# A change to a kernel

A Trainium2 kernel in raw Bass. Each change is traced through the code before it is run; then its result is given, and at the end why.

## The inputs

From the reference program:

~~~python
D_MODEL = 1024
BATCH = 1
SEQ = 256
DEPTH = 1
MEM_LEN = 256
HEAD_DIM = 64
LRU_WIDTH = D_MODEL // 2
LRU_BLOCKS = 8
LRU_BLOCK_W = LRU_WIDTH // LRU_BLOCKS
CONV_W = 4
LRU_C = 8.0
MOBA_HEADS = 4
MOBA_WIDTH = MOBA_HEADS * HEAD_DIM
MOBA_BLOCK = 256
MOBA_TOPK = 3
Q_CHUNK = 128
MEM_HEADS = 4
MEM_WIDTH = MEM_HEADS * HEAD_DIM
MIX_WIDTH = LRU_WIDTH + MOBA_WIDTH + MEM_WIDTH
IN_WIDTH = 2 * LRU_WIDTH + 3 * MOBA_WIDTH + MEM_WIDTH
D_FF = ((8 * D_MODEL // 3 + 127) // 128) * 128
NORM_EPS = 1e-6
DEPTH_2 = 2
CHUNK = 64
Q_BLOCK = 128
EPS = 1e-6
MAX_OFFSET = 4096
HG_HEADS = 4
HG_DK = 128
HG_DV = 128
HG_WIDTH = HG_HEADS * HG_DV
MLA_HEADS = 8
MLA_NOPE = 64
MLA_ROPE = 32
MLA_V = 64
MLA_Q_LORA = 384
MLA_KV_LORA = 256
MLA_DQK = MLA_NOPE + MLA_ROPE
MLA_WIDTH = MLA_HEADS * MLA_V
ROPE_BASE = 10000.0
N_EXPERTS = 16
N_GROUPS = 4
EXPERTS_PER_GROUP = N_EXPERTS // N_GROUPS
TOPK_GROUPS = 1
TOP_K = 2
D_EXPERT = 512
IN_COLS = int(sum(IN_SIZES))
_drawn_inputs = setup_inputs
def setup_inputs(seed=0):
    out = dict(first_inputs(seed))
    for name, value in second_inputs(seed + 1).items():
        if name != "x":
            out[name + "_2"] = value
    return out
def setup_inputs(seed=0):
    import zlib
    import numpy as np
    out = dict(_drawn_inputs(seed))
    spreads = {}
    factors = {'ffn1_norm': 3.167,
     'mix_norm': 4.784,
     'mem_norm': 8.0,
     'lru_a_b': 27.211,
     'lru_x_b': 21.348,
     'moba_q_norm': 6.528,
     'moba_k_norm': 4.124,
     'mem_q_norm': 5.165,
     'mem_k_norm': 8.0,
     'ffn2_norm': 3.191,
     'norm1_g_2': 4.068,
     'hg_lb_logits_2': 4.631,
     'hg_norm_g_2': 29.069,
     'q_norm_g_2': 21.704,
     'kv_norm_g_2': 19.268,
     'final_g_2': 8.724,
     'lru_conv_b': 3.359,
     'norm2_g_2': 8.0,
     'router_bias_2': 8.0}
    for name, (base, spread) in spreads.items():
        noise = np.random.default_rng([zlib.crc32(name.encode()), seed]).standard_normal(out[name].shape)
        drawn = base * np.exp(spread * noise) if base else spread * noise
        out[name] = __import__('jax').numpy.asarray(drawn.astype(out[name].dtype))
    for name, factor in factors.items():
        out[name] = (out[name] * factor).astype(out[name].dtype)
    return out
~~~

## The kernel

This version passes the check below. Parts that the changes do not touch are left out, as marked.

~~~python
from contextlib import ExitStack
import numpy as np
import concourse.bass as bass
from concourse import mybir
F32 = mybir.dt.float32
F32R = mybir.dt.float32r
I32 = mybir.dt.int32
U8 = mybir.dt.uint8
ALU = mybir.AluOpType
ACT = mybir.ActivationFunctionType
AX = mybir.AxisListType
P = 128
SEQ = 256
T = SEQ // P
D = 1024
KC = D // P
# ... lines 17 to 19 left out
LC = LW // P
LRU_C = 8.0
DFF = 2816
LAYERS = 2
HGH, DK = 4, 128
QL, KVL, ROPE, NOPE, MV = 384, 256, 32, 64, 64
MH = 8
DQK = NOPE + ROPE
NE, NG, EPG, DE = 16, 4, 4, 512
CHUNK = 64
FB = 256
RING = 6
TILE = 2048
# ... lines 33 to 43 left out
HALF, QUART = P // 2, P // 4
WIDE = (3, 6, 9, 12)
NARROW = tuple(p for p in range(1, NE) if p not in WIDE)
QUARTER = (2, 5, 8, 11, 14, 15)
# ... lines 48 to 53 stand in the diff
    off = {"gate": 0, "up": 1}[kind]
    return off if c == 0 else 3 * c - 1 + off
def build(nc, a):
    ctx = ExitStack()
    with ctx:
        def sb(name, shape, dt=F32):
            return ctx.enter_context(nc.sbuf_tensor("sb_" + name, shape, dt))
        def sem(name):
            return ctx.enter_context(nc.semaphore(name))
        bank = [ctx.enter_context(nc.psum_tensor(f"bank{i}", [P, 512], F32)) for i in range(8)]
# ... lines 64 to 69 stand in the diff
        small_a = sb("small_a", [P, 2, 512])
        small_b_at = nc.sbuf_base
# ... lines 72 to 84 left out
        lbc = sb("lbc", [P, 8, HGH])
# ... lines 86 to 92 left out
        ranks = sb("ranks", [P, 3, NE])
        rank = ranks[:, 0, :]
        router = sb("router", [P, KC, 32])
        rbias = sb("rbias", [P, NE])
        fits = sb("fits", [P, 8], I32)
        by_slot = sb("by_slot", [P, 8])
        w_slot = by_slot[:, 0:1]
# ... lines 100 to 104 left out
        def view(at, *shape):
            n = int(np.prod(shape))
            assert at + n <= ARENA, (at, shape)
            v = arena[:, at:at + n]
            if len(shape) == 2:
                v = v.rearrange("p (a b) -> p a b", b=shape[1])
            if len(shape) == 3:
                v = v.rearrange("p (a b c) -> p a b c", b=shape[1], c=shape[2])
            if len(shape) == 4:
                v = v.rearrange("p (a b c d) -> p a b c d", b=shape[1], c=shape[2], d=shape[3])
            return v
        def rounded(name, at, *shape):
            assert at + int(np.prod(shape)) <= ARENA
            return nc.alloc_sbuf_tensor_at("sb_" + name, [P, *shape], F32R, offset=arena_at + 4 * at)
        def over(name, at, *shape):
            return nc.alloc_sbuf_tensor_at("sb_" + name, [P, *shape], F32R, offset=at)
        w_hi = rounded("w_hi", 10240, 2, TILE)
        w_lo = over("w_lo", ring_at, RING, TILE)
        hT_hi = over("hT_hi", hT_at, KC, SEQ)
# ... lines 124 to 147 left out
        xl = view(19456, LC, SEQ + 4)
# ... lines 149 to 151 left out
        lt = view(2048, LC, SEQ)
        lt2 = view(3072, LC, SEQ)
        gel = view(5120, LC, SEQ)
# ... lines 155 to 207 left out
        key = view(7424, NE)
# ... lines 209 to 216 left out
        moe_hi = rounded("moe_hi", 10240, 3, TILE)
# ... lines 218 to 224 left out
        posT = rounded("posT", 18432, SEQ)
        pos_bc = view(18688, NE, SEQ)
        pick = rounded("pick", 22784, T, PICKS)
        rt = dist[:, :, :].rearrange("p t (a b) -> p (t a) b", b=T * NE)
        slot_no = view(24064, T * NE)
        before = view(24096, P)
        slot_row = view(24224, PICKS)
        pick_own = view(24224, T, P)
        off_f = view(24880, 2, NE)
# ... lines 234 to 240 stand in the diff
            return P if e in WIDE else QUART if e in QUARTER else HALF
# ... lines 242 to 248 left out
        rows, row_loads = {}, []
        def param(tile, name, ap, n):
            at = sum(v[2] for v in rows.values() if v[0] == tile)
# ... lines 252 to 278 left out
        def col(name, i=0, n=1):
            tile, at, _ = rows[name]
            return pcol[:, tile, at + i:at + i + n]
        stream, place, total = [], {}, 0
# ... lines 283 to 314 left out
        for l in range(LAYERS):
# ... lines 316 to 336 left out
            expert_tiles(f"moe.{l}", in_rows(a["w_gate_2"][l]), in_rows(a["w_up_2"][l]), by_expert(a["w_down_2"][l]))
        class Signals(dict):
            def __missing__(self, name):
# ... lines 340 to 362 stand in the diff
                return FIRST.index(kind)
            if e == 1 and kind in FIRST[0:4]:
                return 6 + FIRST.index(kind)
            if kind in ("d0", "d1"):
                return 6 * NE - 2 + ("d0", "d1").index(kind) if e == NE - 1 else 10 + 6 * (e - 1) + ORDER.index(kind)
            return 10 + 6 * (e - 2) + ORDER.index(kind)
        def wide_tile(kind, e):
            return 6 * WIDE.index(e) + FIRST.index(kind)
        def ring_tile(buf, pos, kind):
            w = buf[:, pos % buf.shape[1], :]
            return w.rearrange("p (k n) -> p k n", n=kind)
# ... lines 374 to 390 left out
        def _(sp):
            sp.dma_start(x[:, :, :], a["x"][0].rearrange("(t p) d -> p t d", p=P)).then_inc(s["x_in"], 16)
            sp.wait_ge(s["zeroed"], 1)
# ... lines 394 to 404 stand in the diff
                    sp.dma_start(prow[heads_row + r:heads_row + r + 1, 1, half * HD:(half + 1) * HD],
                                 a[name]).then_inc(s["rows_in_hw"], 16)
            for l in range(LAYERS):
                sp.dma_start(abrow[0:48, l, :], a["ada_b_2"][l].rearrange("(r c) -> r c", c=P)).then_inc(s["rows_in_hw"], 16)
            for entry in stream:
# ... lines 410 to 413 left out
                if len(entry) == 4:
                    _, gate, up, down = entry
# ... lines 416 to 419 left out
                    load(pos + 1, half(gate, 0, 0))
                    load(pos + 2, half(gate, 0, 1))
# ... lines 422 to 428 stand in the diff
                        load(pos + tile_of("g0", p), half(gate, e, 0), i, STEP)
                        load(pos + tile_of("g1", p), half(gate, e, 1), i, STEP)
                        load(pos + tile_of("u1", p), half(up, e, 1), i, STEP)
                    def down_up(p, e, e_before, i=0):
                        load(pos + tile_of("u0", p), half(up, e, 0), i, STEP)
# ... lines 434 to 442 stand in the diff
                        third = expert_at(3, i)
# ... lines 444 to 453 left out
                _, n, gate, up, down = entry
                layer = ("ffn1", "ffn2").index(entry[0])
                ada_w = a["ada_w_2"][layer].rearrange("(k p) n -> p k n", p=P)
                def ada_load(g, j, i=0):
# ... lines 458 to 466 left out
                    dst = ada_in[:, j % 2, 0:src.shape[1] * src.shape[2]].rearrange("p (k n) -> p k n", n=src.shape[2])
                    sp.dma_start(dst, src).then_inc(ada_full[j % 2], 16)
                def step(i, c, first=False):
# ... lines 470 to 494 left out
        def _(pool):
            done = [0]
            def link(ins):
                done[0] += 1
                ins.then_inc(s["pool_chain"], 1)
                pool.wait_ge(s["pool_chain"], done[0])
# ... lines 501 to 538 left out
            for column, n in ((half_col, HALF), (quarter_col, QUART)):
                for g in range(P // n):
# ... lines 541 to 551 stand in the diff
            upper = []
# ... lines 553 to 566 left out
            for l in range(LAYERS):
                pool.wait_ge(s["x"], 16 + 8 * l)
                pool.iota(slot_row, [[1, PICKS]], base=1, channel_multiplier=0, allow_small_or_imprecise_dtypes=True)
# ... lines 570 to 575 stand in the diff
                pool.wait_ge(s["xn_hi"], l + 1)
                by_row = xn[:, :, :].rearrange("p t (h q k) -> p (t h) k q", h=2, k=4)
                hi, lo = [z[:, :, :].rearrange("p t (h k q) -> p (t h) k q", h=2, k=4) for z in xn_parts]
                pool.tensor_tensor(lo, by_row, hi.bitcast(F32), ALU.subtract).then_inc(s["xn_lo"], 1)
            pool.dma_start(fin, a["final_g_2"].partition_broadcast(P)).then_inc(s["small_loads"], 16)
        @block.scalar
        def _(act):
# ... lines 583 to 597 left out
            def rows(t):
                norms[0] += 1
                act.wait_ge(s["inv"], norms[0])
                c = slice(512, D)
                A(xn[:, t, c], x[:, t, c], ACT.Copy, scale=stat[:, 4, t:t + 1]).then_inc(s["xn_act"], 1)
# ... lines 603 to 619 left out
            def turn(run, dst, scale, bias):
# ... lines 621 to 626 left out
            def every_token(l):
                pos0 = place[f"moe.{l}"]
                def step(e, i=0):
# ... lines 630 to 642 left out
            def turn_parts(run, scale, ks=range(KC)):
                for k in ks:
# ... lines 645 to 647 left out
                    if k % 2:
                        ins.then_inc(s["hT_hi"], 1)
            def turn_parts_biased(run, scale, bias):
                for k in range(KC):
# ... lines 652 to 655 left out
                    if k % 2:
# ... lines 657 to 663 stand in the diff
                    A(mix_hi(name)[:, c], ring[:, pos % RING, c], ACT.Copy).then_inc(s["mix_hi"], 1)
            def ffn_begin(name, halves=(0, 1)):
                pos = place[name]
                act.wait_ge(ring_full[pos % RING], 16 * (pos // RING + 1))
                for half in halves:
                    c = slice(half * TILE // 2, (half + 1) * TILE // 2)
                    A(w_hi[:, 0, c], ring[:, pos % RING, c], ACT.Copy).then_inc(s["w_hi"], 1)
            def ffn(name, n, base, between=None):
                pos0 = place[name]
# ... lines 673 to 681 left out
                    act.wait_ge(tiles_used, RING * i + (pos0 + ffn_pos(n, "gate", c) + 1))
# ... lines 683 to 688 left out
                def step(i, c):
# ... lines 690 to 707 left out
            def sparse(l):
                pos0 = place[f"moe.{l}"]
                def consumed(kind, e, i=0):
# ... lines 711 to 724 stand in the diff
                      bias=modp[:, 0, k:k + 1]).then_inc(s["xg_act"], 1)
                def window(e, i=0):
                    off = act.value_load(order_i[0:1, 1, bass.ds(TURN * i + e, 1)], min_val=0, max_val=T * SEQ)
                    act.wait_ge(s["w_psum"], TURN * i + (NE * l + e))
                    if e in WIDE:
                        A(pick_own, pick[:, :, bass.ds(off, P)].bitcast(F32), ACT.Copy).then_inc(s["pick_own"], 1)
                        A(xw_parts[0][:, :, :], xg[:, :, bass.ds(off, P)], ACT.Copy)
                        A(xw_wide, xg[:, :, bass.ds(off, P)], ACT.Copy).then_inc(s["wide_in"], 1)
# ... lines 733 to 854 left out
# ... lines 855 to 873 stand in the diff
# ... lines 874 to 880 left out
# ... lines 881 to 888 stand in the diff
            A(v2[:, 0], two[2], ACT.Copy).then_inc(s["v_out"], 1)
# ... lines 890 to 892 left out
            for r in range(8):
# ... lines 894 to 914 stand in the diff
# ... lines 915 to 920 left out
            A(mixT[:, 6:8, :], PV_BANK[1][:, :].rearrange("p (a c) -> p a c", a=2), ACT.Copy).then_inc(s["mix_heads"], 1)
# ... lines 922 to 928 stand in the diff
# ... lines 929 to 931 left out
            for l in range(LAYERS):
# ... lines 933 to 994 left out
                for n, L in enumerate(LEVELS):
# ... lines 996 to 1001 left out
                    dst = hf[:, :, :].rearrange("p h s -> p (h s)").rearrange("p (m two c) -> p m two c", two=2, c=L)
# ... lines 1003 to 1071 left out
        @block.tensor
# ... lines 1073 to 1079 stand in the diff
            def turn(ks=range(KC), by_row=False):
# ... lines 1081 to 1085 left out
                for t, k in order:
                    pe.wait_ge(s["xn"], T * (turns[0] - 1) + t + 1 + (turns[0] > 1))
# ... lines 1088 to 1165 left out
            def rows_product(pos, lhs, out, start, stop, i=0, by_quarter=False):
# ... lines 1167 to 1175 left out
                ins.then_inc(tiles_used, 1)
            def every_token(l):
                pos0 = place[f"moe.{l}"]
                def rows(kind, e, out, kh, i=0):
                    at = pos0 + tile_of(kind, e)
                    landed(at, i)
                    w = slot_view(at, 512)
# ... lines 1183 to 1193 stand in the diff
                def gate_up(e, i=0):
                    rows("g0", e, bank[4:6], 0, i)
                    rows("g1", e, bank[4:6], 1, i)
                    rows("u1", e, bank[6:8], 1, i)
                rows("u0", 0, bank[6:8], 0)
                gate_up(0)
# ... lines 1200 to 1210 stand in the diff
                h_parts = (hT_hi, hT_lo)
                hid_parts = (hid_hi, hid_lo)
                def parts(i, q, kind):
                    pe.wait_ge(s["w_lo"], RING * i + (3 * base + q + 1))
                    return ring_tile(w_hi, q, kind), ring_tile(w_lo, pos0 + q, kind)
                def first(i, c, early=False):
# ... lines 1217 to 1259 left out
            def sparse(l):
                pos0 = place[f"moe.{l}"]
                W6 = 6 * len(WIDE)
                def gather():
                    pe.wait_ge(s["routed"], 3 * l + 1)
                    pe.wait_ge(s["xn_hi"], l + 1)
                    pe.wait_ge(s["xn_lo"], l + 1)
# ... lines 1267 to 1270 left out
                        ins.then_inc(s["gathered"], 1)
# ... lines 1272 to 1282 stand in the diff
                            pe.wait_ge(s["narrow_in"], 2 * i + (len(NARROW) * l + NARROW.index(e) + 1))
                        else:
                            pe.wait_ge(s["xg_act"], (KC // 2) * l + 2 * kh + 2)
                            pe.wait_ge(s["xg_dve"], (KC // 2) * l + 2 * kh + 2)
                        w = whole(kind, e, 512, i)
                        m, xw = slots_of(e), input_of(e)
                        for k in range(4):
                            for c in range(P // m):
                                ins = mm(out[c * m:(c + 1) * m, 0:4 * m], xw[:, 4 * kh + k, :],
                                         w[:, k, c * 4 * m:(c + 1) * 4 * m], start=kh == 0 and k == 0, stop=kh == 1 and k == 3)
                        ins.then_inc(tiles_used, 1)
                        return
                    pe.wait_ge(s["wide_lo"], i + (len(WIDE) * l + WIDE.index(e) + 1))
                    w = parts(kind, e, 512, i)
                    for k in range(4):
                        for m, (xp, wp) in enumerate(PARTS):
                            ins = mm(out[:, :], xw_parts[xp][:, 4 * kh + k, 0:P], w[wp][:, k, :],
                                     start=kh == 0 and k == 0 and m == 0, stop=kh == 1 and k == 3 and m == 2)
                    ins.then_inc(tiles_used, 1)
# ... lines 1302 to 1316 left out
                def down(e, i=0):
                    pe.wait_ge(s["m_hid_hi"], TURN * i + (NE * l + e + 1))
                    if e not in WIDE:
                        if e in QUARTER:
                            for kh, kind in enumerate(("d0", "d1")):
                                w = whole(kind, e, 1024, i)
                                for kk in range(2):
                                    for c in range(4):
                                        ins = mm(bank[6][c * QUART:(c + 1) * QUART, 0:SEQ],
                                                 hidT_quarter[:, (2 * kh + kk) * QUART:(2 * kh + kk + 1) * QUART],
                                                 w[:, kk, c * SEQ:(c + 1) * SEQ], start=kh == 0 and kk == 0, stop=kh == 1 and kk == 1)
                                ins.then_inc(tiles_used, 1)
                            return
                        h = hidT_half.rearrange("p (j s) -> p j s", j=2)
                        for kh, kind in enumerate(("d0", "d1")):
                            w = whole(kind, e, 1024, i)
                            for kk in range(2):
                                for c in range(2):
                                    ins = mm(bank[6][c * HALF:(c + 1) * HALF, :], h[:, kk, kh * HALF:(kh + 1) * HALF],
                                             w[:, kk, c * 512:(c + 1) * 512], start=kh == 0 and kk == 0, stop=kh == 1 and kk == 1)
                            ins.then_inc(tiles_used, 1)
                        return
                    pe.wait_ge(s["m_hid_lo"], i + (len(WIDE) * l + WIDE.index(e) + 1))
                    h = [z.rearrange("p (k s) -> p k s", k=4) for z in (hidT_hi, hidT_lo)]
                    for kh, kind in enumerate(("d0", "d1")):
                        w = parts(kind, e, 1024, i)
                        for kk in range(2):
                            for m, (hp, wp) in enumerate(PARTS):
                                for half in range(2):
                                    ins = mm(bank[6 + half][:, :], h[hp][:, 2 * kh + kk, :], w[wp][:, kk, half * 512:(half + 1) * 512],
                                             start=kh == 0 and kk == 0 and m == 0, stop=kh == 1 and kk == 1 and m == 2)
                        ins.then_inc(tiles_used, 1)
# ... lines 1349 to 1391 left out
                def gate_up(e, i=0):
                    pe.wait_ge(s["w_slot"], TURN * i + (NE * l + e + 1))
                    rows("g0", e, bank[4], 0, i)
                    rows("g1", e, bank[4], 1, i)
                    rows("u1", e, bank[5], 1, i)
                def expert(e, i=0):
                    rows("u0", e, bank[5], 0, i)
                    weights(e, i)
                    down(e - 1, i)
                    gate_up(e, i)
                    scatter(e - 1, i)
                    turn_hidden(e, i)
# ... lines 1404 to 1496 left out
            def scores(att):
                for t in range(T):
# ... lines 1499 to 1503 left out
                                     qkT[par * HD:(par + 1) * HD, 2 * att + 1, pair, 0:keys], start=True, stop=True)
# ... lines 1505 to 1516 stand in the diff
                             xb[:, c, :], start=True, stop=True)
# ... lines 1518 to 1532 stand in the diff
            pe.wait_ge(s["att_bank"], 2)
            for h in range(4):
                for t in range(T):
                    for kb in range(T):
                        ins = tr(PT_BANK[1][h][:, kb * SEQ + t * P:kb * SEQ + (t + 1) * P],
# ... lines 1538 to 1544 stand in the diff
            ins.then_inc(s["att_pT"], 1)
# ... lines 1546 to 1787 left out
        def _(v):
            done = [0]
            def link(ins):
                done[0] += 1
                ins.then_inc(s["dve_chain"], 1)
                v.wait_ge(s["dve_chain"], done[0])
# ... lines 1794 to 1904 left out
            def ffn(name, n, base, between=(), behind=KC):
                pos0 = place[name]
                def split(i, q):
                    for half in range(2):
                        v.wait_ge(s["w_hi"], 2 * RING * i + (2 * (3 * base + q) + half + 1))
                        c = slice(half * TILE // 2, (half + 1) * TILE // 2)
                        slot = (pos0 + q) % RING
# ... lines 1912 to 1916 left out
                    v.wait_ge(tiles_used, RING * i + (pos0 + ffn_pos(n, "up", c) + 1))
# ... lines 1918 to 1940 left out
                def step(i, c, meanwhile=lambda n: None):
# ... lines 1942 to 1969 left out
# ... lines 1970 to 1980 stand in the diff
                    ts(xg[:, k, 0:2 * SEQ], IN_BANK[k][:, :], modp[:, 1, k:k + 1], modp[:, 0, k:k + 1], M, AD)\
                        .then_inc(s["xg_dve"], 1)
                def wide_input(e, i=0):
                    v.wait_ge(s["wide_in"], i + (len(WIDE) * l + WIDE.index(e) + 1))
                    tt(xw_parts[1][:, :, :], xw_wide, xw_parts[0][:, :, :].bitcast(F32), ALU.subtract).then_inc(s["wide_lo"], 1)
                def weights(e, i=0):
                    v.wait_ge(s["w_psum"], TURN * i + (NE * l + e + 1))
                    cp(w_slot, bank[4][:, 0:1]).then_inc(s["w_slot"], 1)
# ... lines 1989 to 2173 left out
            def taps(j):
# ... lines 2175 to 2182 left out
                else:
# ... lines 2184 to 2190 stand in the diff
            link(tt(lruc[:, 4, :], lruc[:, 3, :], lruc[:, 3, :], M))
# ... lines 2192 to 2196 left out
            link(stt(lruc[:, 5, :], lruc[:, 6, :], 2.0, lruc[:, 7, :], M, AD))
# ... lines 2198 to 2204 stand in the diff
            link(sum_squares(2, 2))
            inverse_root(16, HD, lambda: taps(2), first=16)
# ... lines 2207 to 2223 left out
            for t in range(T):
                v.wait_ge(s["att_s"], t + 1)
                for par in range(2):
                    for pair in range(2):
                        r = 8 + 2 * (2 * pair + par) + t
                        ins = v.tensor_reduce(stat[:, 7, r:r + 1], S_BANK[1][2 * t + par][:, pair * SEQ:(pair + 1) * SEQ], AX.X, ALU.max)
            link(ins)
# ... lines 2231 to 2237 stand in the diff
            ins.then_inc(s["att_p"], 1)
            by_t = att_p[0].rearrange("p (h t) c -> p h t c", t=T)
            neg_top, sums, top, inv_sum = [stat[:, n, 0:8].rearrange("p (h t) -> p h t", t=T) for n in (4, 5, 7, 6)]
            for t in range(T):
# ... lines 2242 to 2248 left out
                v.wait_ge(s["att_bank"], t + 1)
# ... lines 2250 to 2256 stand in the diff
                    ins = ts(by_t[:, h, t, 0:keys], by_t[:, h, t, 0:keys], inv_sum[:, h, t:t + 1], None, M)
            ins.then_inc(s["att_p"], 1)
            v.wait_ge(s["att_pT"], 1)
# ... lines 2260 to 2273 stand in the diff
            link(tt(li[:, :, :], li[:, :, :], lt[:, :, :], M))
            link(v.tensor_tensor_scan(lt_flat, a_flat,
                                      li[:, :, :].rearrange("p c s -> p (c s)"), 0.0, M, AD))
            tt(mixT[:, 0:4, :], lt[:, :, :], gel[:, :, :], M).then_inc(s["mix_step_dve"], 1)
# ... lines 2278 to 2287 left out
            for l in range(LAYERS):
# ... lines 2289 to 2558 left out
                tt(r(15), r(13), mx.unsqueeze(2).broadcast_to([P, T, NE]), M).then_inc(s["combine"], 1)
                v.wait_ge(s["counts"], run)
# ... lines 2561 to 2577 stand in the diff
                link(v.tensor_reduce(own2[:, 1, :], rows3(own), AX.X, AD))
                link(tt(own2[:, 2, :], own2[:, 1, :], own2[:, 0, :], ALU.subtract))
# ... lines 2580 to 2590 left out
                ts(turned_order, ranks[:, 2, :], own_rank, None, ALU.is_equal).then_inc(s["routed"], 1)
                def order_row(src):
                    v.wait_ge(s["pos_turned"], 3 * l + 1)
                    cp(order_i[0:1, :, :].rearrange("p a e -> p (a e)"), src[0:1, 0:2 * NE]).then_inc(s["order"], 1)
                v.wait_ge(s["fits"], run)
                fits_ = v.value_load(fits[0:1, 0:1], min_val=0, max_val=1)
# ... lines 2597 to 2602 stand in the diff
                    cp(combT[:, :], bank[2][0:NE, 0:SEQ]).then_inc(s[f"full_dve.{l}"], 1)
                    v.wait_ge(s[f"full_pe.{l}"], 2)
                    for n in range(4, 8):
# ... lines 2606 to 2612 stand in the diff
                        for name, n in SLOT_COUNTS["v"]:
# ... lines 2614 to 2616 left out
            v.wait_ge(s["xn"], 17)
# ... lines 2618 to 2638 left out
~~~

## The check

Each version is built for the chip and then run in the instruction-level simulator with its race detector on. The run must end, and the outputs must be finite and agree with the reference within bounds. A version can fail by a data race, a semaphore race, a deadlock, NaN or inf, wrong values, a read of memory that it has not written, or a refusal by the build. The simulator fills memory that was never written with NaN and refuses most reads of bytes that still belong to an earlier tile.

## Change 1, to the kernel above

~~~diff
--- before.py
+++ after.py
@@ -48,6 +48,8 @@
 N_HALF = len(NARROW) - len(QUARTER)
 TURN = 3
 STEP = 6 * TURN
+SLOTS = 9
+ROUNDS = STEP // SLOTS
 def ffn_pos(n, kind, c):
     if kind == "down":
         return 3 * n - 1 if c == n - 1 else 3 * c + 4
@@ -64,6 +66,7 @@
         x = sb("x", [P, T, D])
         hT_at = nc.sbuf_base
         hT = sb("hT", [P, KC, SEQ])
+        xn_at = nc.sbuf_base
         xn = sb("xn", [P, T, D])
         ring_at = nc.sbuf_base
         ring = sb("ring", [P, RING, TILE])
@@ -234,7 +237,10 @@
         own = view(24912, T * NE)
         own2 = view(24944, 3, T)
         fin = level_mask[:, :, :].rearrange("p a b -> p (a b)")
-        sel_r = over("sel_r", hT_at, NE, P)
+        sel_r = rounded("sel_r", 10240, NE, P)
+        hT_copy = view(16384, KC, SEQ)
+        more_slots = (view(8192, TILE), xn[:, :, :].rearrange("p t d -> p (t d)"), hT[:, :, :].rearrange("p k s -> p (k s)"))
+        more_lo = (rounded("lo_6", 8192, TILE)[:, :], over("lo_7", xn_at, TILE)[:, :], hT_hi[:, :, :].rearrange("p k s -> p (k s)"))
         hid, hidT_hi, hidT_lo = small_a[:, 1, :], hid_hi[:, 0, :], hid_hi[:, 1, :]
         hidT_half, hidT_quarter = small_b[:, 0, 0:SEQ], small_b[:, 0, 0:P]
         def slots_of(e):
@@ -340,23 +346,52 @@
                 self[name] = sem(name)
                 return self[name]
         s = Signals()
-        ring_full = [sem(f"ring_full{i}") for i in range(RING)]
+        ring_full = [sem(f"ring_full{i}") for i in range(SLOTS)]
         tiles_used = sem("tiles_used")
         ada_full = [sem(f"ada_full{n}") for n in range(2)]
         block = ctx.enter_context(nc.Block())
+        def in_moe(pos):
+            for l in range(LAYERS):
+                if 0 <= pos - place[f"moe.{l}"] < 6 * NE:
+                    return l, pos - place[f"moe.{l}"]
+            return None
+        def slot_of(pos):
+            moe = in_moe(pos)
+            if not moe:
+                return pos % RING
+            k = moe[1] % SLOTS
+            return (place[f"moe.{moe[0]}"] + k) % RING if k < RING else k
+        def loads_of_slot(pos):
+            moe = in_moe(pos)
+            rounds = -(-6 * NE // SLOTS)
+            if not moe:
+                past = sum(pos >= place[f"moe.{l}"] for l in range(LAYERS))
+                return pos // RING + 1 - past * (NE - rounds)
+            l, rel = moe
+            k, turn = rel % SLOTS, rel // SLOTS
+            if k < RING:
+                return (place[f"moe.{l}"] + k) // RING + 1 - l * (NE - rounds) + turn
+            return l * (rounds - 1) + turn + 1
+        def slot_at(pos):
+            k = slot_of(pos)
+            return ring[:, k, :] if k < RING else more_slots[k - RING]
+        def lo_at(pos):
+            k = slot_of(pos)
+            return w_lo[:, k, :] if k < RING else more_lo[k - RING]
         def slot_view(pos, kind):
-            w = ring[:, pos % RING, :]
+            w = slot_at(pos)
             if kind == 3 * QL:
                 return w[:, 0:3 * QL].rearrange("p (k n) -> p k n", k=3)
             if kind in (512, 1024):
                 return w.rearrange("p (k n) -> p k n", n=kind)
             return w[:, 0:KC * kind].rearrange("p (k n) -> p k n", k=KC)
+        MIX_ACT = dict(small_exp=1, xl=2, mem_qk=3, lru_ri=4, moba_qk=5, mem_exp=6, lru_a=7, moba_exp=8, gel=10, lru_mult=11)
         MIX_STEP = dict(mem_qkn=1, lru_xb=2, mem_qk=3, moba_qkn=4, moba_qk=5, mem_pT_out=6, lru_m2=7, mix_lru=8)
         SLOT_COUNTS = dict(
             act=(("xg_act", KC // 2), ("moe_hi", 12 * len(WIDE)), ("pick_own", NE - 1),
                  ("wide_in", len(WIDE)), ("narrow_in", len(NARROW)), ("m_silu", NE), ("m_hid_hi", NE), ("ye_hi", NE), ("pos_out", NE // 2)),
             pe=(("gathered", KC), ("pos_turned", 2), ("pos_bc", NE // 2), ("w_psum", NE), ("m_hidT", NE), ("scattered", NE), ("put_round", len(QUARTER))),
-            v=(("xg_dve", KC // 2), ("moe_lo", 6 * len(WIDE)), ("wide_lo", len(WIDE)), ("posT", 4), ("w_slot", NE),
+            v=(("xg_dve", KC // 2), ("moe_lo", 6 * len(WIDE)), ("wide_lo", len(WIDE)), ("w_slot", NE),
                ("m_prod", NE), ("m_hid_lo", len(WIDE)), ("put", NE), ("ye_lo", len(WIDE))))
         def tile_of(kind, e):
             if e == 0:
@@ -394,11 +429,15 @@
             for tile_, at, n, ap in row_loads[1::3]:
                 sp.dma_start(prow[at:at + n, tile_, :], ap).then_inc(s["rows_in_hw"], 16)
             def load(pos, src, i=0, step=RING):
-                if not (isinstance(i, int) and pos < RING):
-                    sp.wait_ge(tiles_used, step * i + (pos - RING + 1))
+                moe = in_moe(pos)
+                if moe and moe[1] >= RING:
+                    if moe[1] >= SLOTS:
+                        sp.wait_ge(tiles_used, step * i + (pos - SLOTS + 1))
+                elif pos >= RING:
+                    sp.wait_ge(tiles_used, pos - RING + 1)
                 n, k = src.shape[2], src.shape[1]
-                dst = ring[:, pos % RING, 0:n * k].rearrange("p (k n) -> p k n", k=k)
-                sp.dma_start(dst, src).then_inc(ring_full[pos % RING], 16)
+                dst = slot_at(pos)[:, 0:n * k].rearrange("p (k n) -> p k n", k=k)
+                sp.dma_start(dst, src).then_inc(ring_full[slot_of(pos)], 16)
             load(0, stream[0][2](0, 0))
             for r, name in enumerate(HEAD_GAINS[2:], 2):
                 for half in range(2):
@@ -422,7 +461,13 @@
                     load(pos + 3, half(up, 0, 1))
                     load(pos + 4, down_half(0, 0))
                     load(pos + 5, down_half(0, 1))
+                    load(pos + 6, half(up, 1, 0))
+                    sp.wait_ge(s["logit_groups"], l + 1)
+                    sp.wait_ge(s["xn_lo"], l + 1)
+                    load(pos + 7, half(gate, 1, 0))
                     sp.wait_ge(s["order"], l + 1)
+                    load(pos + 8, half(gate, 1, 1))
+                    load(pos + 9, half(up, 1, 1))
                     def expert_at(p, i=0):
                         return sp.value_load(order_i[0:1, 0, bass.ds(TURN * i + p, 1)], min_val=0, max_val=NE - 1)
                     def gate_up(p, e, i=0):
@@ -434,9 +479,6 @@
                         load(pos + tile_of("d0", p - 1), down_half(e_before, 0), i, STEP)
                         load(pos + tile_of("d1", p - 1), down_half(e_before, 1), i, STEP)
                         gate_up(p, e, i)
-                    e1 = expert_at(1)
-                    load(pos + 6, half(up, e1, 0))
-                    gate_up(1, e1)
                     with sp.Fori(0, (NE - 4) // TURN) as i:
                         before_, wide = expert_at(1, i), expert_at(2, i)
                         down_up(2, wide, before_, i)
@@ -541,11 +583,11 @@
                     link(pool.iota(column[g * n:(g + 1) * n, :], [[0, 1]], base=0, channel_multiplier=1,
                                    allow_small_or_imprecise_dtypes=True))
             n_wide = len(WIDE)
-            pool.memset(ranks[:, 2, 1:2], float(n_wide))
-            for p, first in ((2, n_wide + N_HALF), (3, 0), (4, n_wide + 1)):
+            pool.memset(ranks[:, 2, 1:2], float(NE - 2))
+            for p, first in ((2, n_wide + N_HALF - 1), (3, 0), (4, n_wide)):
                 ins = pool.iota(ranks[:, 2, p::TURN], [[1, len(range(p, NE, TURN))]], base=first, **row)
             link(ins)
-            pool.memset(ranks[:, 2, NE - 1:NE], float(NE - 2))
+            pool.memset(ranks[:, 2, NE - 1:NE], float(NE - 3))
             pool.memset(level_mask[:, 0:7, :], 0.0)
             link(pool.memset(chunk_seg[:, :], 1.0))
             pool.memset(chunk_seg[:, :].rearrange("p (m c) -> p m c", c=CHUNK)[:, :, 0:1], 0.0)
@@ -570,6 +612,7 @@
                 pool.iota(slot_col[:, 0:1], [[0, 1]], base=0, channel_multiplier=1, allow_small_or_imprecise_dtypes=True)
                 pool.memset(xg[:, :, 2 * SEQ:PICKS], 0.0)
                 pool.memset(key[:, 0:1], -1.0)
+                pool.memset(key[:, 1:2], -0.5)
                 link(pool.memset(before, 1.0))
                 pool.affine_select(out=before, in_=before, compare_op=ALU.is_ge, fill=0.0, base=-1,
                                    pattern=[[1, P]], channel_multiplier=-1).then_inc(s["slot_patterns"], 1)
@@ -657,7 +700,7 @@
                         ins.then_inc(s["hT_hi"], 1)
             def split(name, after=None, halves=(0, 1)):
                 pos, j = place[name], split_no[name]
-                act.wait_ge(ring_full[pos % RING], 16 * (pos // RING + 1))
+                act.wait_ge(ring_full[slot_of(pos)], 16 * loads_of_slot(pos))
                 used(after or split_tiles[j - 2])
                 for half in halves:
                     c = slice(half * TILE // 2, (half + 1) * TILE // 2)
@@ -711,14 +754,14 @@
                     act.wait_ge(tiles_used, STEP * i + (pos0 + tile_of(kind, e) + 1))
                 def hi(kind, e, i=0):
                     at, j = pos0 + tile_of(kind, e), wide_tile(kind, e)
-                    act.wait_ge(ring_full[at % RING], 16 * TURN * i + 16 * (at // RING + 1))
+                    act.wait_ge(ring_full[slot_of(at)], 16 * ROUNDS * i + 16 * loads_of_slot(at))
                     if j % 6 >= 3:
                         consumed(FIRST[j % 6 - 3], e, i)
                     else:
                         act.wait_ge(tiles_used, STEP * i + (pos0 + tile_of(FIRST[j % 6 + 3], e) + 1 - STEP))
                     for half in range(2):
                         c = slice(half * TILE // 2, (half + 1) * TILE // 2)
-                        A(moe_hi[:, j % 3, c], ring[:, at % RING, c], ACT.Copy).then_inc(s["moe_hi"], 1)
+                        A(moe_hi[:, j % 3, c], slot_at(at)[:, c], ACT.Copy).then_inc(s["moe_hi"], 1)
                 def expert_input(k):
                     act.wait_ge(s["gathered"], KC * l + k + 1)
                     A(xg[:, k, 0:2 * SEQ], IN_BANK[k][:, :], ACT.Identity, scale=modp[:, 1, k:k + 1],
@@ -855,19 +898,19 @@
             def qk_out(w, run):
                 act.wait_ge(s["qkT"], run)
                 A(qkT[:, w], QK_BANK[w][:, :].rearrange("p (a c) -> p a c", a=2), ACT.Identity, scale=col("heads", w))\
-                    .then_inc(s["qk_act"], 1)
+                    .then_inc(s["mix_step_act"], 1)
             square_piece(3, "mem_kv0")
             used("mem_kv1")
             A(v2[:, 1], two[2], ACT.Copy).then_inc(s["v_out"], 1)
             act.wait_ge(s["small_in"], 2)
             A(lruc[:, 2, :], lruc[:, 1, :], ACT.Exp, scale=-1.0)
             A(lbc[:, 2, :], lbc[:, 0, :], ACT.Exp)
-            A(lbc[:, 3, :], lbc[:, 1, :], ACT.Exp).then_inc(s["small_exp"], 1)
+            A(lbc[:, 3, :], lbc[:, 1, :], ACT.Exp).then_inc(s["mix_step_act"], 1)
             act.wait_ge(s["zeroed"], 4)
             for n, name in enumerate(("w_in7", "w_in4")):
                 split(name)
                 ins = A(xl[:, 2 * n:2 * n + 2, 3:3 + SEQ], two[3 + n], ACT.Copy)
-            ins.then_inc(s["xl"], 1)
+            ins.then_inc(s["mix_step_act"], 1)
             split("w_in5")
             square_piece(2, "w_in7")
             root(next(roots))
@@ -881,8 +924,8 @@
             for g, gate, bias in ((0, lr, "ab"), (1, li, "xb")):
                 for c in range(LC):
                     ins = A(gate[:, c, :], LRU_BANK[2 * g + c // 2][:, (c % 2) * SEQ:(c % 2 + 1) * SEQ], ACT.Sigmoid, bias=col(bias, c))
-            ins.then_inc(s["lru_ri"], 1)
-            act.wait_ge(s["lru_ri"], 1)
+            ins.then_inc(s["mix_step_act"], 1)
+            act.wait_ge(s["mix_step_act"], MIX_ACT["lru_ri"])
             for c in range(LC):
                 A(lt[:, c, :], lr[:, c, :], ACT.Tanh, scale=lruc[:, 9, c:c + 1])
             used("w_in6")
@@ -894,21 +937,21 @@
                 h, t = r // 2, r % 2
                 ins = A(att_p[1][:, r, :], S_BANK[1][2 * t + h % 2][:, (h // 2) * SEQ:(h // 2 + 1) * SEQ], ACT.Exp,
                         bias=stat[:, 4, 8 + r:9 + r], scale=HD ** -0.5, accum_out=stat[:, 5, 8 + r:9 + r])
-            ins.then_inc(s["att_exp"], 1)
+            ins.then_inc(s["mix_step_act"], 1)
             for c in range(LC):
                 ins = A(lt2[:, c, :], lr[:, c, :], ACT.Exp, scale=lruc[:, 8, c:c + 1])
-            ins.then_inc(s["lru_a"], 1)
+            ins.then_inc(s["mix_step_act"], 1)
             for t in range(T):
                 act.wait_ge(s["att_max"], 2 + t)
                 keys = SEQ if t else P
                 for r in range(t, 8, T):
                     ins = A(att_p[0][:, r, 0:keys], att_p[0][:, r, 0:keys], ACT.Exp, bias=stat[:, 4, r:r + 1], scale=HD ** -0.5,
                             accum_out=stat[:, 5, r:r + 1])
-                ins.then_inc(s["att_exp"], 1)
+                ins.then_inc(s["mix_step_act"], 1)
             used("w_in3")
             for n, gate_bank in enumerate((two[2], two[5])):
                 ins = A(gel[:, 2 * n:2 * n + 2, :], gate_bank, ACT.Gelu_apprx_tanh)
-            ins.then_inc(s["xl"], 1)
+            ins.then_inc(s["mix_step_act"], 1)
             act.wait_ge(s["att_pT"], 1)
             for h in range(2):
                 ins = A(mem_pT[:, h].rearrange("p a b -> p (a b)"), PT_BANK[1][h][:, :], ACT.Copy)
@@ -922,7 +965,7 @@
             act.wait_ge(s["att_pv"], 2)
             A(mixT[:, 4:6, :], PV_BANK[0][:, :].rearrange("p (a c) -> p a c", a=2), ACT.Copy).then_inc(s["mix_heads"], 1)
             act.wait_ge(s["mix_step_dve"], MIX_STEP["lru_m2"])
-            A(lt[:, :, :], lt[:, :, :], ACT.Sqrt).then_inc(s["lru_mult"], 1)
+            A(lt[:, :, :], lt[:, :, :], ACT.Sqrt).then_inc(s["mix_step_act"], 1)
             act.wait_ge(s["ada_turned"], 1)
             A(ada_rows, bank[0][:, :], ACT.Copy).then_inc(s["ada_rows"], 1)
             ffn_begin("ffn2")
@@ -1073,7 +1116,7 @@
         def _(pe):
             mm, tr = pe.matmul, pe.transpose
             def landed(pos, i=0):
-                pe.wait_ge(ring_full[pos % RING], 16 * i + 16 * (pos // RING + 1))
+                pe.wait_ge(ring_full[slot_of(pos)], 16 * ROUNDS * i + 16 * loads_of_slot(pos))
             PARTS = ((0, 0), (0, 1), (1, 0))
             QUARTERS = ((0, 0), (0, 1), (1, 0), (1, 1))
             turns = [0]
@@ -1183,11 +1226,11 @@
                     for j in range(4):
                         for k in range(4):
                             ins = mm(out[j // 2][:, (j % 2) * SEQ:(j % 2 + 1) * SEQ], w[:, k, j * P:(j + 1) * P],
-                                     hT[:, 4 * kh + k, :], start=kh == 0 and k == 0 and j % 2 == 0,
+                                     hT_copy[:, 4 * kh + k, :], start=kh == 0 and k == 0 and j % 2 == 0,
                                      stop=kh == 1 and k == 3, skip_group_check=True)
                     ins.then_inc(tiles_used, 1)
                 def down(e, i=0, first=False, last=False):
-                    pe.wait_ge(s[f"full_dve.{l}"], 2 * i + (2 * e + 4))
+                    pe.wait_ge(s[f"full_dve.{l}"], 2 * TURN * i + (2 * e + 4))
                     h = small_b[:, :, :].rearrange("p a (b s) -> p (a b) s", b=2)
                     for kh, kind in enumerate(("d0", "d1")):
                         rows_product(pos0 + tile_of(kind, e), h[:, 2 * kh:2 * kh + 2, :], acc, first and kh == 0, last and kh == 1, i)
@@ -1200,11 +1243,16 @@
                 down(0, first=True)
                 rows("u0", 1, bank[6:8], 0)
                 gate_up(1)
-                with pe.Fori(0, NE - 2) as i:
-                    pe.wait_ge(s[f"full_dve.{l}"], 2 * i + 6)
-                    rows("u0", 2, bank[6:8], 0, i)
-                    down(1, i)
-                    gate_up(2, i)
+                def expert(e, i=0):
+                    pe.wait_ge(s[f"full_dve.{l}"], 2 * TURN * i + (2 * e + 2))
+                    rows("u0", e, bank[6:8], 0, i)
+                    down(e - 1, i)
+                    gate_up(e, i)
+                with pe.Fori(0, (NE - 4) // TURN) as i:
+                    for e in (2, 3, 4):
+                        expert(e, i)
+                expert(NE - 2)
+                expert(NE - 1)
                 down(NE - 1, last=True)
             def ffn(name, n, base, turned):
                 pos0 = place[name]
@@ -1272,11 +1320,10 @@
                 def parts(kind, e, n, i):
                     j = wide_tile(kind, e)
                     pe.wait_ge(s["moe_lo"], 6 * i + (W6 * l + j + 1))
-                    return ring_tile(moe_hi, j, n), ring_tile(w_lo, pos0 + tile_of(kind, e), n)
+                    return ring_tile(moe_hi, j, n), ring_tile(lo_at(pos0 + tile_of(kind, e)).unsqueeze(1), 0, n)
                 def whole(kind, e, n, i):
-                    at = pos0 + tile_of(kind, e)
-                    pe.wait_ge(ring_full[at % RING], 16 * TURN * i + 16 * (at // RING + 1))
-                    return ring_tile(ring, at, n)
+                    landed(pos0 + tile_of(kind, e), i)
+                    return slot_view(pos0 + tile_of(kind, e), n)
                 def rows(kind, e, out, kh, i=0):
                     if e not in WIDE:
                         if e:
@@ -1505,12 +1552,12 @@
                     ins.then_inc(s["att_s"], 1)
             pe.wait_ge(s["mix_step_dve"], MIX_STEP["mem_qkn"])
             turn_heads((2, 3))
-            pe.wait_ge(s["xl"], 1)
+            pe.wait_ge(s["mix_step_act"], MIX_ACT["xl"])
             pe.wait_ge(s["small_loads"], SMALL_IN)
             pe.wait_ge(s["mix_step_dve"], MIX_STEP["lru_xb"])
             for g in range(2):
                 if g:
-                    pe.wait_ge(s["qk_act"], 1)
+                    pe.wait_ge(s["mix_step_act"], MIX_ACT["mem_qk"])
                     pe.wait_ge(s["mix_step_dve"], MIX_STEP["mem_qk"])
                 for c in range(LC):
                     ins = mm(LRU_BANK[2 * g + c // 2][:, (c % 2) * SEQ:(c % 2 + 1) * SEQ], lru_w_all[:, g, c, :],
@@ -1518,15 +1565,15 @@
             ins.then_inc(s["lru_gates"], 1)
             pe.wait_ge(s["v_out"], 1)
             by_token("w_in6", bank[2], hT_lo)
-            pe.wait_ge(s["lru_ri"], 1)
+            pe.wait_ge(s["mix_step_act"], MIX_ACT["lru_ri"])
             scores(1)
             pe.wait_ge(s["mix_step_dve"], MIX_STEP["moba_qkn"])
             turn_heads((0, 1))
             pe.wait_ge(s["v_out"], 2)
             by_feature("w_in2", bank[2], hT_lo)
-            pe.wait_ge(s["qk_act"], 2)
+            pe.wait_ge(s["mix_step_act"], MIX_ACT["moba_qk"])
             pe.wait_ge(s["mix_step_dve"], MIX_STEP["moba_qk"])
-            pe.wait_ge(s["att_exp"], 1)
+            pe.wait_ge(s["mix_step_act"], MIX_ACT["mem_exp"])
             scores(0)
             by_feature("w_in3", bank[5], hT_lo)
             pe.wait_ge(s["att_p"], 1)
@@ -1538,7 +1585,7 @@
                                  att_p[1][:, 2 * h + t, kb * P:(kb + 1) * P], ident[:, :])
             ins.then_inc(s["att_pT"], 1)
             pe.wait_ge(s["att_p"], 2)
-            pe.wait_ge(s["xl"], 2)
+            pe.wait_ge(s["mix_step_act"], MIX_ACT["gel"])
             for c in range(12):
                 h, (t, kb) = c // 3, ((0, 0), (1, 0), (1, 1))[c % 3]
                 ins = tr(PT_BANK[0][c // 4][:, (c % 4) * P:(c % 4 + 1) * P], att_p[0][:, 2 * h + t, kb * P:(kb + 1) * P], ident[:, :])
@@ -1970,11 +2017,11 @@
             def sparse(l):
                 pos0 = place[f"moe.{l}"]
                 def lo(kind, e, i=0):
-                    slot, j = (pos0 + tile_of(kind, e)) % RING, wide_tile(kind, e)
+                    at, j = pos0 + tile_of(kind, e), wide_tile(kind, e)
                     for half in range(2):
                         v.wait_ge(s["moe_hi"], 12 * i + (12 * len(WIDE) * l + 2 * j + half + 1))
                         c = slice(half * TILE // 2, (half + 1) * TILE // 2)
-                        ins = tt(w_lo[:, slot, c], ring[:, slot, c], moe_hi[:, j % 3, c].bitcast(F32), ALU.subtract)
+                        ins = tt(lo_at(at)[:, c], slot_at(at)[:, c], moe_hi[:, j % 3, c].bitcast(F32), ALU.subtract)
                     ins.then_inc(s["moe_lo"], 1)
                 def expert_input(k):
                     v.wait_ge(s["gathered"], KC * l + k + 1)
@@ -2184,7 +2231,7 @@
                     ins.then_inc(s["mix_step_dve"], 1)
             sum_squares(3, 1)
             split("w_in7")
-            v.wait_ge(s["small_exp"], 1)
+            v.wait_ge(s["mix_step_act"], MIX_ACT["small_exp"])
             link(ts(lruc[:, 3, :], lruc[:, 2, :], 2.0, None, AD))
             link(v.reciprocal(lruc[:, 3, :], lruc[:, 3, :]))
             link(tt(lruc[:, 3, :], lruc[:, 2, :], lruc[:, 3, :], M))
@@ -2198,7 +2245,7 @@
             ts(lruc[:, 8, :], lruc[:, 5, :], -LRU_C, None, M)
             link(ts(lruc[:, 9, :], lruc[:, 5, :], LRU_C, None, M))
             split("w_in4")
-            v.wait_ge(s["xl"], 1)
+            v.wait_ge(s["mix_step_act"], MIX_ACT["xl"])
             taps(0)
             taps(1)
             split("w_in5")
@@ -2231,7 +2278,7 @@
             ts(stat[:, 4, 8:16], stat[:, 7, 8:16], -HD ** -0.5, None, M).then_inc(s["att_max"], 1)
             qk_out(1, 2)
             split("w_in3")
-            v.wait_ge(s["att_exp"], 1)
+            v.wait_ge(s["mix_step_act"], MIX_ACT["mem_exp"])
             link(v.reciprocal(stat[:, 6, 8:16], stat[:, 5, 8:16]))
             for r in range(8):
                 ins = ts(att_p[1][:, r, :], att_p[1][:, r, :], stat[:, 6, 8 + r:9 + r], None, M)
@@ -2250,7 +2297,7 @@
                 link(v.tensor_reduce(top[:, :, t:t + 1], by_t[:, :, t, 0:keys], AX.X, ALU.max))
                 ts(neg_top[:, :, t], top[:, :, t], -HD ** -0.5, None, M).then_inc(s["att_max"], 1)
             for t in range(T):
-                v.wait_ge(s["att_exp"], 2 + t)
+                v.wait_ge(s["mix_step_act"], MIX_ACT["moba_exp"] + t)
                 keys = SEQ if t else P
                 link(v.reciprocal(inv_sum[:, :, t], sums[:, :, t]))
                 for h in range(4):
@@ -2260,14 +2307,14 @@
             for h in range(2, 4):
                 ins = cp(mem_pT[:, h].rearrange("p a b -> p (a b)"), PT_BANK[1][h][:, :])
             ins.then_inc(s["mix_step_dve"], 1)
-            v.wait_ge(s["lru_a"], 1)
+            v.wait_ge(s["mix_step_act"], MIX_ACT["lru_a"])
             sc = small_a[:, :, :].rearrange("p a b -> p (a b)")
             lt_flat = lt[:, :, :].rearrange("p c s -> p (c s)")
             a_flat = lt2[:, :, :].rearrange("p c s -> p (c s)")
             link(tt(sc, a_flat, a_flat, M))
             link(stt(sc, sc, 1.0, lt_flat, AD, M))
             ts(lt_flat, sc, 1.0e-30, None, ALU.max).then_inc(s["mix_step_dve"], 1)
-            v.wait_ge(s["lru_mult"], 1)
+            v.wait_ge(s["mix_step_act"], MIX_ACT["lru_mult"])
             v.memset(lt[:, :, 0:1], 1.0)
             v.memset(lt2[:, :, 0:1], 0.0)
             link(tt(li[:, :, :], li[:, :, :], xb[:, :, :], M))
@@ -2561,17 +2608,18 @@
                 rows3 = lambda z: z.rearrange("p (t e) -> p t e", t=T)
                 count = bank[1][:, 2 * NE:3 * NE]
                 most = rt[:, 5, 0:8]
-                v.max(most, count[:, 1:NE])
+                v.tensor_reduce(rt[:, 5, 12:13], count[:, 0:2], AX.X, ALU.max)
+                v.max(most, count[:, 2:NE])
                 link(v.tensor_tensor_scan(off_f[:, 0, :], ones[:, 0:NE], count, 0.0, M, AD))
-                tt(rt[:, 5, 8:9], most[:, len(WIDE):len(WIDE) + 1], count[:, 0:1], ALU.max)
-                ts(rt[:, 5, 16:16 + NE - 1], count[:, 1:NE], float(QUART), None, ALU.is_gt)
+                tt(rt[:, 5, 8:9], most[:, len(WIDE):len(WIDE) + 1], rt[:, 5, 12:13], ALU.max)
+                ts(rt[:, 5, 16:16 + NE - 2], count[:, 2:NE], float(QUART), None, ALU.is_gt)
                 link(tt(off_f[:, 1, :], off_f[:, 0, :], count, ALU.subtract))
-                v.tensor_reduce(rt[:, 5, 10:11], rt[:, 5, 16:16 + NE - 1], AX.X, AD)
+                v.tensor_reduce(rt[:, 5, 10:11], rt[:, 5, 16:16 + NE - 2], AX.X, AD)
                 ts(rt[:, 5, 9:10], most[:, 0:1], float(P), None, ALU.is_le)
                 link(stt(rows3(own), rows3(bank[1][:, 0:2 * NE]), 1.0, off_f[:, 1:2, :].broadcast_to([P, T, NE]), AD, AD))
-                link(stt(rt[:, 5, 11:12], rt[:, 5, 10:11], float(len(WIDE) + N_HALF), rt[:, 5, 9:10], ALU.is_le, M))
-                stt(fits[:, 0:1], rt[:, 5, 8:9], float(HALF), rt[:, 5, 11:12], ALU.is_le, M).then_inc(s["fits"], 1)
-                stt(key[:, 1:NE], count[:, 1:NE], float(NE), rank[:, 1:NE], M, AD)
+                link(stt(rt[:, 5, 11:12], rt[:, 5, 10:11], float(len(WIDE) + N_HALF - 1), rt[:, 5, 9:10], ALU.is_le, M))
+                stt(fits[:, 0:1], rt[:, 5, 8:9], float(0), rt[:, 5, 11:12], ALU.is_le, M).then_inc(s["fits"], 1)
+                stt(key[:, 2:NE], count[:, 2:NE], float(NE), rank[:, 2:NE], M, AD)
                 tt(own, own, rt[:, 14, :], M)
                 link(stt(slot_no, bank[1][:, 0:2 * NE], 1.0, rt[:, 14, :], AD, M))
                 v.tensor_reduce(own2[:, 0, :], rows3(own), AX.X, ALU.max)
@@ -2597,6 +2645,10 @@
                 with v.If(fits_):
                     sparse(l)
                 with v.Else():
+                    v.wait_ge(s["xn_lo"], run)
+                    v.wait_ge(s["pos_turned"], 3 * l + 1)
+                    cp(hT_copy, hT[:, :, :]).then_inc(s["posT"], 4)
+                    v.wait_ge(s["posT"], 4 * run)
                     order_row(bank[3])
                     cp(sel[0:NE, :, :], turned_order[0:NE, :].unsqueeze(2).broadcast_to([NE, NE, P]))
                     v.wait_ge(s[f"full_pe.{l}"], 1)
@@ -2606,7 +2658,6 @@
                         ins = cp(cb[:, 2 * n:2 * n + 2, :].rearrange("p a b -> p (a b)"), bank[n][:, :])
                     ins.then_inc(s[f"full_dve.{l}"], 1)
                     v.wait_ge(s[f"full_dve.{l}"], 2)
-                    v.wait_ge(s["xn_lo"], run)
                     v.wait_ge(s[f"full_act.{l}"], 1)
                     every_token(l)
                     if l < LAYERS - 1:
~~~

### Trace

1. Hunks in order.
 - SLOTS=9, ROUNDS=18//9=2; `xn_at` recorded.
 - `sel_r` moves from hT to arena 10240; `hT_copy` at 16384; `more_slots`/`more_lo` give slots 6, 7, 8 = arena 8192, xn, hT.
 - Nine `ring_full`; `slot_of`, `loads_of_slot`, `slot_at`, `lo_at`; `MIX_ACT`; `posT` leaves SLOT_COUNTS["v"].
 - SP `load` waits; expert 1 loaded statically, with waits on `logit_groups`, `xn_lo`, `order`.
 - Pool `ranks` rows; `key[:,1:2]`=-0.5.
 - ACT `split`/`hi` waits; several one-off semaphores merged into `mix_step_act`.
 - PE `landed`, dense loop, `parts`/`whole`, merged waits.
 - DVE `lo`, merged waits, routing counts, `float(0)` in `fits`, `hT_copy` in the Else.

2. Slots: does `loads_of_slot` count the DMAs? 96 tiles over 9 slots: rounds=11. Relative slots 0..5 get 11 loads, 6..8 get 10 (96=10*9+6). For k<6 the count before is `(place+k)//6`, less 5 per earlier moe (16-11); for k>=6 it is `l*10+turn+1`. After a moe, `pos//6+1-5*past`. All agree. A loop trip moves 18 tiles, two per slot: `16*ROUNDS*i`=32i. Agrees.

3. Is a slot refilled too early? rel 9 waits tiles_used >= pos-8, so rel 0 is consumed. The first tile after a moe, rel 96, has ring slot place%6; its last holder is rel 90 (90%9=0), and `pos-RING+1` names exactly rel 90. rel 0..5 keep the old distance. Closed. `ffn_begin` retains `pos // RING + 1`, which would be too high after a moe, but ffn1 and ffn2 precede both moe layers, and `past`=0 there.

4. First use of the new slots. rel 6 writes arena 8192..10239 after the load of rel 5, which waits tiles_used >= pos0, so all earlier tiles of the layer are consumed. Other tenants of these words stand in left-out lines. rel 7 writes xn after `logit_groups` and `xn_lo`; the pool subtraction is the printed late reader of xn and it signals `xn_lo`. rel 8 writes hT after `order`. Expert 1 is static, so position 1 must be expert 1; see step 5.

5. Ranks: N_HALF=11-6=5. p=2,5,8,11,14 get 8..12; p=3,6,9,12 get 0..3; p=4,7,10,13 get 4..7; p=15 gets 13 after the link; p=1 gets 14. With position 0 at 15 this is a permutation. Key -0.5 is above -1 and below every count*16+rank, hence rank 14: expert 1 lands at position 1. The key memset sits beside the -1 one, ahead of `slot_patterns`.

6. `fits`: `stt(fits, rt8, 0.0, rt11, is_le, M)`. rt8 is the maximum of the fifth-largest count and the counts of experts 0 and 1. It is zero only if no more than four experts hold all tokens and 0 and 1 are empty. For ordinary routing fits=0, so Else runs in both layers. The question becomes whether the dense path is right; sparse lines such as `sel_r` and `lo_at` are built but not executed.

7. Operands of the routing block: `v.max` over 14 values is enough for eight; `rt[:,5,12:13]` is clear of 0:8, 8..11 and 16..29; its reader stands after a linked scan issued later on the same engine. The reduce, max and compare forms read PSUM through one tensor input each. No refusal appears.

8. Dense, DVE side: wait xn_lo, wait pos_turned 3l+1, `cp(hT_copy, hT)` with posT +4, wait posT 4*run, then `order_row`. Could SP overwrite hT before the copy? SP's rel 8 waits `order`, raised after the copy completes. The router's PE reads of hT precede pos_turned on the in-order PE. Could posT be met by a different increment? The Else no longer bumps it from the list, so 4 per layer remains; nothing else increments it in this branch.

9. Does PE read `hT_copy` before it is written? `rows("u0",0)` prints only `landed`; the caller's lines are left out. Banks 6:8, which it writes, are those DVE drains into `cb` between full_pe 2 and full_dve 2, and DVE itself awaits that before its part; the caller's ordering for those banks also covers the copy, which is earlier on DVE. The words 16384..18431 end exactly where `posT` starts (18432); `moe_hi` ends at 16384. Pool's xn_lo production is awaited before the copy, so an overlap with that data would be ordered too.

10. Dense PE loop: `Fori(0,4)` over e=2,3,4 covers 2..13, then 14, 15, `down(15)`. Trip 0, e=2: wait full_dve 6, down(1) waits 6. Trip 3, e=4 (13): wait 18+10=28=2*13+2. e=14: 30; down(15): 34=2+2*16. Tile order u0, down of the previous, gate_up matches `tile_of` (rel 10+6*(e-2)+...). landed agrees with step 2. `rows_product` takes i too; its lines are left out but its `pos` goes through the shared helpers if it uses them.

11. Deadlock? SP stops at `order` after rel 7; `order` needs xn_lo and pos_turned, neither of which needs rel 8. rel 9 needs rel 0 consumed by PE, and rel 0 has landed. From there consumption is nine tiles behind loading. No cycle.

12. Next layer: xn, hT and arena 8192 are rewritten after the final `down`, whose results DVE reads before the next norm. Slot 7's last tile is rel 88, slot 8's rel 89, slot 6's rel 87, all consumed before rel 95.

13. `mix_step_act`: increments in print order are small_exp 1, xl 2, mem qk 3, lru_ri 4, moba qk 5, mem_exp 6, lru_a 7, moba_exp 8 and 9, gel 10, lru_mult 11. The two `qk_out` calls stand in left-out lines; their table places fit the PE waits (mem heads turned before lru, moba before scores(0)). All increments are ACT's, whose queue the Trainium skill calls strict FIFO, so a value names one instruction. The ACT self-wait on 4 follows its increment. DVE's `gel` read is covered by 11.

14. Weighing: the constant 0 forces the dense path, which still computes the full result in fp32. The riskiest new access is the DMA of rel 8 into hT while the dense path needs hT; `cp(hT_copy, ...)` before `order` closes it. Residual risk lies in hidden tenants of arena 8192 and 16384 and in hidden dense lines. No printed line shows a fault; a pass is the forecast.

Verdict before the run: it passes the check (chance of passing: 70 in 100).

### Result

The version failed with a data race.

~~~text
RaceCondition: Single-core race (core 0)
WRITE(sb_ring) without proper synchronization with prior op READ(sb_w_lo_50) which is PE instruction #407, but this WRITE is only synchronized with PE instructions through #404. The current op is SDMA packets on HWDGE queue of SP (qSPDynamicHW) engines 0,1,2,3,4,5,6,7,8,9,10,11,12,13,14,15 (#33 on engine 0).
Prior Instruction I-3355 :  PE Matmult out=[dt.float32@bank7_set:[[512, 128], [1, 256]]] in=[dt.float32r@sb_hT_hi_51_set:[[2048, 128], [1, 256]], dt.float32r@sb_w_lo_50_set+6144:[[12288, 128], [1, 128]]] start_tensor_calc=False stop_tensor_calc=False tile_size=(128, 128) tile_position=(0, 0) 
Current Instruction I-120 :  SP DMACopy out=[dt.float32@sb_ring_set+6144:[[12288, 128], [256, 8], [1, 256]], R64[SP_bcreg0_lo:SP_bcreg0_hi]] in=[dt.float32@in_ffn1_w_in_set:R[SP_tmp_118][[5632, 128], [720896, 8], [1, 256]], R64[SP_bcreg0_lo:SP_bcreg0_hi]] queue=qSPDynamicHW mode=Copy oob_is_err=True cce_op=AluOpType.bypass single_packet=False ant_dge_precooked=True  update:S[ring_full3]+=16
~~~

## Trying a fix

The message names an SP load of `ffn1` weights into `ring` at element offset 6144, which is slot 3 (3 * 2048). PE instruction #407 may still be reading `w_lo` there, whose bytes lie over the ring; the load is ordered only after #404. Before the change `load` waited for `step * i + (pos - RING + 1)`. The new `elif pos >= RING` branch waits for `pos - RING + 1`, without the trip term, and drops the wait altogether for `pos < RING`. The ffn loads likely pass a loop register as `i`, so later trips wait only for the first trip's count. A repair can restore both the term and the old guard. `landed` has the reverse slip: `16 * ROUNDS * i` is right for eighteen tiles in nine slots, but six ffn tiles in six slots need `16 * i`.

~~~diff
--- before.py
+++ after.py
@@ -434,6 +434,6 @@
                     if moe[1] >= SLOTS:
                         sp.wait_ge(tiles_used, step * i + (pos - SLOTS + 1))
-                elif pos >= RING:
-                    sp.wait_ge(tiles_used, pos - RING + 1)
+                elif not (isinstance(i, int) and pos < RING):
+                    sp.wait_ge(tiles_used, step * i + (pos - RING + 1))
                 n, k = src.shape[2], src.shape[1]
                 dst = slot_at(pos)[:, 0:n * k].rearrange("p (k n) -> p k n", k=k)
@@ -1117,5 +1117,6 @@
             mm, tr = pe.matmul, pe.transpose
             def landed(pos, i=0):
-                pe.wait_ge(ring_full[slot_of(pos)], 16 * ROUNDS * i + 16 * loads_of_slot(pos))
+                rounds = ROUNDS if in_moe(pos) else 1
+                pe.wait_ge(ring_full[slot_of(pos)], 16 * rounds * i + 16 * loads_of_slot(pos))
             PARTS = ((0, 0), (0, 1), (1, 0))
             QUARTERS = ((0, 0), (0, 1), (1, 0), (1, 1))
~~~

Each looped ffn load again waits for the tile six places earlier in its own trip, as the passing kernel did. The first six expert tiles use the integer 0 for `i`, so their wait stays the same, and the expert loads keep their nine-slot distance. `landed` changes only outside the expert streams. The run stopped early, so a second fault may still hide in the new arena, `xn` and `hT` slots or in the merged counts, where some lines are left out. Chance of passing: 70 in 100.

The patched version passed the check.

The run confirms that restoring the trip term and the old guard in `load` cures the race, and nine-slot loading stays; the patched version was not run on a chip. The ffn lines that call `load` are left out; that they pass a register is inferred from the source address `R[SP_tmp_118]` in the message and borne out by the pass. The `landed` hunk was not tested alone: whether an ffn loop passes it a register stands in left-out lines, so its "reverse slip" is a guess. The forecast's "in its own trip" is false: a trip is six tiles, so the tile six places earlier belongs to the trip before.

## Why change 1 failed

The deciding rule, from the Trainium skill's DMA page, is that the issuing sequencer waits on semaphores and the DMA engines do not. Before the change `step * i` in that wait moved each refill's bound with the trip, and the guard let only static first loads go unwaited. A chip could therefore overwrite weights during the matmul (not run).

The trace in hindsight. Step 3 is the miss. It asked "Is a slot refilled too early?" and closed with "rel 0..5 keep the old distance", testing only the new slots, the expert tiles and the static tiles after a layer. Step 1 merely noted "SP `load` waits". No step set the removed line `step * i + (pos - RING + 1)` beside the new `pos - RING + 1`.

The distance was taken as static. Yet ACT waits `RING * i + (pos0 + ffn_pos(n, "gate", c) + 1)`, and DVE and PE count by `RING * i` too, while `load` keeps the default `step=RING` and the SP stream has `step(i, c, first=False)`. With `i` = 1 and `pos` = 9, the old wait is 6 + 4 = 10 and the new one 4.

Step 14's "No printed line shows a fault" is false: the `load` hunk prints it.

To carry over. When a change splits a shared load helper by tile kind, evaluate its wait for every caller, including a register trip count with a static position below the ring size. A dropped `step * i` leaves a wait that is enough for the first trip alone.
